# A change to a kernel

A Trainium2 kernel in raw Bass. Each change is traced through the code before it is run; then its result is given, and at the end why.

## The inputs

From the reference program:

~~~python
D_MODEL = 2048
BATCH = 1
SEQ = 256
DEPTH = 1
GRID_W = 64
NA_HEADS = 8
NA_HEAD_DIM = 128
NA_WIDTH = NA_HEADS * NA_HEAD_DIM
NA_MAX_ROWS = 8
NA_COLS = 16
S5_GROUP = 16
S5_GROUPS = 64
S5_WIDTH = S5_GROUP * S5_GROUPS
S5_STATE = 64
D_FF = 256 * (-(-8 * D_MODEL // (3 * 256)))
IN_COLS = 3 * NA_WIDTH + S5_WIDTH + 2 * D_MODEL
LN_EPS = 1e-5
DEEPNORM_ALPHA = (2.0 * DEPTH) ** 0.25
DEEPNORM_BETA = (8.0 * DEPTH) ** -0.25
kernel_name = "hybrid_natten_s5_gated_deepnorm"
_drawn_inputs = setup_inputs
def setup_inputs(seed: int = 0) -> dict:
    key = jax.random.key(seed)
    ks = jax.random.split(key, 32)
    f32 = jnp.float32
    L = DEPTH
    nrm = lambda k, shape, sc: jax.random.normal(k, shape, f32) * sc
    n = jnp.arange(S5_STATE, dtype=f32)
    return {
        "x": nrm(ks[0], (BATCH, SEQ, D_MODEL), 1.0),
        "w_in": nrm(ks[1], (L, D_MODEL, IN_COLS), D_MODEL ** -0.5),
        "b_gate": nrm(ks[2], (L, 2 * D_MODEL), 0.02),
        "na_rpb": nrm(ks[3], (L, NA_HEADS, 2 * NA_MAX_ROWS - 1, 2 * NA_COLS - 1), 0.1),
        "w_na_out": nrm(ks[4], (L, NA_WIDTH, D_MODEL), NA_WIDTH ** -0.5),
        "s5_a_re": -0.5 + nrm(ks[5], (L, 2, S5_GROUPS, S5_STATE), 0.01),
        "s5_a_im": math.pi * n + nrm(ks[6], (L, 2, S5_GROUPS, S5_STATE), 0.01),
        "s5_log_dt": jax.random.uniform(ks[7], (L, 2, S5_GROUPS), f32, math.log(1e-3), math.log(1e-1)),
        "s5_b_re": nrm(ks[8], (L, 2, S5_GROUPS, S5_STATE, S5_GROUP), (2 * S5_GROUP) ** -0.5),
        "s5_b_im": nrm(ks[9], (L, 2, S5_GROUPS, S5_STATE, S5_GROUP), (2 * S5_GROUP) ** -0.5),
        "s5_c_re": nrm(ks[10], (L, 2, S5_GROUPS, S5_GROUP, S5_STATE), (2 * S5_STATE) ** -0.5),
        "s5_c_im": nrm(ks[11], (L, 2, S5_GROUPS, S5_GROUP, S5_STATE), (2 * S5_STATE) ** -0.5),
        "s5_d": nrm(ks[12], (L, S5_GROUPS, S5_GROUP), 1.0),
        "w_glu": nrm(ks[13], (L, S5_WIDTH, S5_WIDTH), S5_WIDTH ** -0.5),
        "b_glu": nrm(ks[14], (L, S5_WIDTH), 0.02),
        "w_s5_out": nrm(ks[15], (L, S5_WIDTH, D_MODEL), S5_WIDTH ** -0.5),
        "w_out": nrm(ks[16], (L, D_MODEL, D_MODEL), DEEPNORM_BETA * D_MODEL ** -0.5),
        "ln1_g": 1.0 + nrm(ks[17], (L, D_MODEL), 0.02),
        "ln1_b": nrm(ks[18], (L, D_MODEL), 0.02),
        "w_ffn_gate": nrm(ks[19], (L, D_MODEL, D_FF), D_MODEL ** -0.5),
        "w_ffn_up": nrm(ks[20], (L, D_MODEL, D_FF), D_MODEL ** -0.5),
        "w_ffn_down": nrm(ks[21], (L, D_FF, D_MODEL), DEEPNORM_BETA * D_FF ** -0.5),
        "ln2_g": 1.0 + nrm(ks[22], (L, D_MODEL), 0.02),
        "ln2_b": nrm(ks[23], (L, D_MODEL), 0.02),
    }
def setup_inputs(seed=0):
    import zlib
    import numpy as np
    out = dict(_drawn_inputs(seed))
    spreads = {}
    factors = {'b_gate': 52.792,
     'na_rpb': 8.0,
     's5_a_re': 64.0,
     's5_a_im': 60.592,
     's5_log_dt': 62.0,
     's5_b_re': 64.0,
     's5_b_im': 64.0,
     's5_c_re': 64.0,
     's5_c_im': 64.0,
     'b_glu': 56.612,
     'ln1_g': 2.712,
     'ln1_b': 2.726,
     'ln2_g': 8.015,
     'ln2_b': 8.153}
    for name, (base, spread) in spreads.items():
        noise = np.random.default_rng([zlib.crc32(name.encode()), seed]).standard_normal(out[name].shape)
        drawn = base * np.exp(spread * noise) if base else spread * noise
        out[name] = __import__('jax').numpy.asarray(drawn.astype(out[name].dtype))
    for name, factor in factors.items():
        out[name] = (out[name] * factor).astype(out[name].dtype)
    return out
~~~

## The kernel

This version passes the check below. Parts that the changes do not touch are left out, as marked.

~~~python
from contextlib import ExitStack
import numpy as np
import concourse.bass as bass
from concourse import mybir
F32 = mybir.dt.float32
F32R = mybir.dt.float32r
I32 = mybir.dt.int32
ALU = mybir.AluOpType
ACT = mybir.ActivationFunctionType
AX = mybir.AxisListType
P = 128
T = 256
TT = T // P
D = 2048
KD = D // P
HEADS = 8
DH = 128
GRID_W = 64
ROWS = T // GRID_W
NA_ROWS = 8
WIN = 16
# ... lines 22 to 27 left out
DFF = 5632
KF = DFF // P
# ... lines 30 to 36 left out
HC = 1024
RAW = 4
SPL = 3
PER_F = 12
TILES = 8
Q = 4
NB = T // Q
# ... lines 44 to 46 left out
BAND, SHIFT = 160, 96
TOK = np.arange(T).reshape(ROWS, GRID_W).T.reshape(-1)
# ... lines 49 to 55 left out
H_WO = H_S5O + KD
H_FF = H_WO + 4 * (KD // 2)
H_DN = H_FF + 4 * KF
H_END = H_DN + 4 * (KF // 2)
# ... lines 60 to 62 left out
N_WO = N_S5O + KD
N_FF = N_WO + 8
N_DN = N_FF + 2 * KF
U_ORDER = [(0, 0), (1, 0), (2, 0), (0, 1), (1, 1), (2, 1)] + [(n, h) for n in range(3, KS) for h in range(2)]
FF_ORDER = [(0, 0), (1, 0), (2, 0), (3, 0), (0, 1), (1, 1), (2, 1), (3, 1), (4, 0), (4, 1), (5, 0), (5, 1)]
LN2_DVE, LN2_POOL = [0, 1, 2, 4, 5, 6], [3, 7]
LN2_BANKS = (0, 1, 2, 3, 6, 7)
U_EVAC = [i + LAG for i, (_, h) in enumerate(U_ORDER) if h == 1]
EXP_C = [1 / 2, 1 / 6, 1 / 24, 1 / 120, 1 / 720, 1 / 5040]
SIN_C = [-1 / 6, 1 / 120, -1 / 5040, 1 / 362880, -1 / 39916800, 1 / 6227020800]
COS_C = [-1 / 2, 1 / 24, -1 / 720, 1 / 40320, -1 / 3628800, 1 / 479001600]
# ... lines 74 to 79 stand in the diff
    with ctx:
        B0 = (nc.sbuf_base + 63) // 32 * 32
        def at(name, shape, dt, kb):
            return nc.alloc_sbuf_tensor_at(name, shape, dt, offset=B0 + int(kb * 1024))
        def sem(name):
            return ctx.enter_context(nc.semaphore(name))
        raw = at("raw", [P, RAW, HC], F32, 0)
        whi = at("whi", [P, SPL, HC], F32R, 16)
        wlo = at("wlo", [P, SPL, HC], F32R, 28)
        act16 = at("act16", [P, KD, 2, T], F32R, 40)
        ident = at("ident", [P, P], F32, 72)
        col = at("col", [P, 80], F32, 72.75)
        stats = at("stats", [P, TT, 4, 6], F32, 73.125)
        lnm = at("lnm", [P, TT, 8], F32, 73.375)
# ... lines 94 to 99 left out
        vout = at("vout", [P, TT, 512], F32, 122)
# ... lines 101 to 124 left out
        vcur = at("vcur", [P, 2, TT, DH], F32, 206.25)
        qk = at("qk", [P, 2, 2, T], F32, 208.25)
        bm = at("bm", [P, 2, TT, BAND], F32, 212.25)
        S = at("S", [P, TT, T + SHIFT], F32, 214.75)
        PT = at("PT", [P, TT, BAND], F32, 217.5)
        sm = at("sm", [P, 4, TT], F32, 220.25)
        act8b = at("act8b", [P, KS, 2, T], F32R, 130)
        mid = at("mid", [P, KF, 2, T], F32R, 74)
        hp = at("hp", [P, TT, D], F32, 162)
        lnrow = at("lnrow", [P, 2, D], F32, 178)
# ... lines 135 to 140 stand in the diff
        usum = at("usum", [P, 2, T], F32, 204)
        ps = [ctx.enter_context(nc.psum_tensor(f"bank{i}", [P, 512], F32)) for i in range(8)]
        VB, YB, AB, WB = 3, 5, 6, 7
        u_dram = nc.dram_tensor("u_dram", [P, KS, T], F32, kind="Internal").ap()
        lam_dram = nc.dram_tensor("lam_dram", [Q - 1, 2 * KS, 2, 4, 2 * NS], F32, kind="Internal").ap()
        lag_dram = nc.dram_tensor("lag_dram", [P, 7 * 32], F32, kind="Internal").ap()
        v_dram = nc.dram_tensor("v_dram", [T, NW], F32, kind="Internal").ap()
        raw_landed = [sem(f"raw_landed{i}") for i in range(RAW)]
        hi_ready, lo_ready, w_used = sem("hi_ready"), sem("lo_ready"), sem("w_used")
        uv_copied, loop_copied, res_added = sem("uv_copied"), sem("loop_copied"), sem("res_added")
# ... lines 151 to 182 left out
        stat_ready, sqrt_loaded, var_ready, sd_ready, ln_step, norm_ready = (
            sem(n) for n in ("stat_ready", "sqrt_loaded", "var_ready", "sd_ready", "ln_step", "norm_ready"))
        hT_odd, norm_second = sem("hT_odd"), sem("norm_second")
        hT_psum, hT_f32, hT_hi, hT_lo, h_step = (sem(n) for n in ("hT_psum", "hT_f32", "hT_hi", "hT_lo", "h_step"))
# ... lines 187 to 196 left out
        def bank_of(n):
            if n < N_V:
                return n
            if n < N_LOOP:
                return (0, 1, 2, 5)[n - N_V]
            if n < N_NA1:
                return n % 3
            if n < N_WO:
                return (0, 1, 2, 3, 4, 7)[(n - N_NA1) % 6]
            if n < N_FF:
                return (5, 6, 4, 7, 0, 1, 2, 3)[n - N_WO]
            if n < N_DN:
                return (n - N_FF) % 6
            return (6 + n - N_DN) % 8
        def bank_before(n):
            return next((o for o in range(n - 1, -1, -1) if bank_of(o) == bank_of(n)), None)
        def taken(n):
# ... lines 214 to 217 left out
            if n < N_WO:
                return x_summed, n - N_NA1 + 1
            if n < N_FF:
                return res_added, n - N_WO + 1
            if n < N_DN:
                return (g_silu, mid_ready)[(n - N_FF) % 2], (n - N_FF) // 2 + 1
            return res_added, 8 + n - N_DN + 1
        def in_blocks(v):
            return v.rearrange("p (j r b) -> p j r b", j=Q, r=ROWS)
        def from_tokens(v):
            return v.rearrange("p (b j r) -> p j r b", j=Q, r=ROWS)
        def in_tokens(v):
# ... lines 230 to 235 stand in the diff
            return (ga if o < 4 else gs)[:, 2 * f + o % 2, :]
        @block.sync
        def _(sp):
            def load(m, c):
                if not (isinstance(m, int) and 12 * m + c < RAW):
# ... lines 241 to 254 left out
            def stage_bias(f):
                sp.dma_start(bm[:, f % 2, :, :], bias[f, :, :].rearrange("p (t n) -> p t n", t=TT)
# ... lines 257 to 275 left out
            sp.dma_start(col[:, :], cols).then_inc(col_landed, 16)
# ... lines 277 to 314 left out
            for c in range(H_NA1, H_S5O + KD):
                if c == H_S5O:
                    sp.wait_ge(ys_lo, 2)
                if c in (H_S5O, H_S5O + 2, H_S5O + 4, H_S5O + 6):
                    b = slice(256 * (c - H_S5O), 256 * (c - H_S5O) + 512)
                    sp.dma_start(hp[:, :, b], xtok[:, b].rearrange("(t p) n -> p t n", p=P)).then_inc(xtok_landed, 16)
                if c in (H_S5O + 8, H_S5O + 11):
                    n = (c - H_S5O - 8) // 3
                    sp.dma_start(lnrow[:, n, :], lnrows[n:n + 1, :].to_broadcast([P, D])).then_inc(ln1_landed, 16)
# ... lines 324 to 327 left out
            c0 = H_FF + 4
# ... lines 329 to 332 left out
            sp.dma_start(lnrow[:, 0, :], lnrows[2:3, :].to_broadcast([P, D])).then_inc(ln2_landed, 16)
            sp.dma_start(lnrow[:, 1, 1536:D], lnrows[3:4, 1536:D].to_broadcast([P, 512])).then_inc(ln2_landed, 16)
# ... lines 335 to 340 left out
            for n, i in enumerate(LN2_DVE):
                sp.wait_ge(ln2_dve, n + 1)
                t, b = i // 4, slice(i % 4 * 512, i % 4 * 512 + (256 if i == LN2_DVE[5] else 512))
                sp.dma_start(out[t * P:(t + 1) * P, b], hp[:, t, b]).then_inc(stored, 16)
            t, b = LN2_DVE[5] // 4, slice(LN2_DVE[5] % 4 * 512 + 256, LN2_DVE[5] % 4 * 512 + 512)
            sp.wait_ge(ln2_dve, 7)
            sp.dma_start(out[t * P:(t + 1) * P, b], hp[:, t, b]).then_inc(stored, 16)
# ... lines 348 to 350 left out
        def _(pool):
            pool.memset(ident[:, :], 0.0).then_inc(const_step, 1)
# ... lines 353 to 360 left out
            pool.memset(lnm[:, :, 7:8], 1.0).then_inc(ones_ready, 1)
# ... lines 362 to 423 left out
            pool.wait_ge(hT_psum, 8)
# ... lines 425 to 440 left out
        def _(act):
            def split_hi(m, c):
                act.wait_ge(raw_landed[c % RAW], 48 * m + 16 * (c // RAW + 1))
                if not (isinstance(m, int) and 12 * m + c < SPL):
                    act.wait_ge(w_used, 12 * m + (c - SPL + 1))
                act.activation(whi[:, c % SPL, :], raw[:, c % RAW, :], ACT.Copy).then_inc(hi_ready, 1)
# ... lines 447 to 450 left out
            def turn_sign(f):
                act.wait_ge(bs_staged, 16 * f + 16)
                act.activation(bs[:, 1, :, :], bs[:, 1, :, :], ACT.Copy, scale=-1.0).then_inc(bs_turned, 1)
            def keep_lam():
                act.wait_ge(lam_turned, 1)
                v = ps[WB][:, :].rearrange("p (a r n) -> p a r n", a=2, r=2)
                for r in range(2):
                    act.activation(lamT[:, :, :, r, :], v[:, :, r, :].rearrange("p a (g n) -> p a g n", g=2), ACT.Copy,
                                   scale=(1.0, -1.0)[r]).then_inc(lam_kept, 1)
# ... lines 460 to 470 left out
            def decay_row(f):
# ... lines 472 to 476 left out
                act.activation(rr[:, :, 1:NB], r4[:, TILES * f:TILES * f + TILES].rearrange("p (t o) -> p t o", o=1)
                               .to_broadcast([P, TILES, NB - 1]), ACT.Copy).then_inc(r_ready, 1)
            def mirror(f):
                h = NB // 2
                act.wait_ge(tab_ready, 2 * f + 2)
                act.activation(ef[:, 0, :, 0:h], ef[:, 0, :, NB - 1:h - 1:-1], ACT.Copy).then_inc(e_mirror, 1)
                act.activation(ef[:, 2, :, 0:h], ef[:, 2, :, NB - 1:h - 1:-1], ACT.Copy, scale=-1.0).then_inc(e_mirror, 1)
                act.wait_ge(e_mirror, 2 * f + 2)
                act.activation(ef[:, 1::2, :, :].rearrange("p e t n -> p e (t n)"),
                               ef[:, 2:3, :, :].rearrange("p e t n -> p e (t n)").to_broadcast([P, 2, TILES * NB]), ACT.Copy,
                               scale=-1.0).then_inc(e_ready, 1)
            def keep_lags(f):
# ... lines 489 to 491 left out
                act.activation(lags[:, :, :].rearrange("p m n -> p (m n)"), ps[WB][:, 0:224], ACT.Copy).then_inc(w_evac, 1)
# ... lines 493 to 496 left out
            def cross_in(t, c):
                act.wait_ge(w_used, c + 1)
                act.activation(in_blocks(u[:, t, :]), from_tokens(ps[bank_of(N_U + t)][:, T:2 * T]), ACT.Copy).then_inc(in_cross, 1)
            act.dma_start(scratch[:, 0:3, :], params).then_inc(par_landed, 16)
            for i in range(XP):
                act.wait_ge(x_landed[i], 16)
                act.activation(act16[:, 2 * i:2 * i + 2, 0, :], xraw[:, 2 * i:2 * i + 2, :], ACT.Copy).then_inc(x_hi, 1)
                if i < 2:
                    act.wait_ge(raw_landed[0] if i else half_landed, 16)
                    act.activation(whi[:, 0, 512 * i:512 * i + 512], raw[:, 0, 512 * i:512 * i + 512], ACT.Copy
                                   ).then_inc(hi_ready if i else half_hi, 1)
# ... lines 508 to 535 left out
            def softmax_norm(f):
                act.wait_ge(sum_inv, f + 1)
                for t in range(TT):
                    act.activation(S[:, t, 0:BAND], S[:, t, 0:BAND], ACT.Copy, scale=sm[:, 3, t:t + 1]).then_inc(p_ready, 1)
# ... lines 540 to 544 left out
            def pt_copy(f):
# ... lines 546 to 548 left out
                act.activation(PT[:, :, :], ps[AB][:, :].rearrange("p (t n) -> p t n", t=TT)[:, :, 0:BAND], ACT.Copy).then_inc(pt_ready, 1)
            def attn_hi(f):
                act.wait_ge(pv_done, f + 1)
                act.activation(act8a[:, f, 0, :], ps[AB][:, 0:T], ACT.Copy).then_inc(att_hi, 1)
            def loop_copy(f, o):
                act.wait_ge(w_used, PER_F * f + (H_LOOP + 2 * o + 2))
                if o < 2 and f >= 2:
                    act.wait_ge(sc_ready, f - 1)
                act.activation(loop_home(f, o), ps[bank_of(N_LOOP + o)][:, T:2 * T], ACT.Copy).then_inc(loop_cross, 1)
            for f in range(HEADS):
                for j in range(PER_F):
# ... lines 560 to 569 left out
                    if f == 0:
                        if j == 0:
                            mirror(0)
                        if j == 1:
                            act.wait_ge(w_used, H_V + 16)
                            act.wait_ge(v_stored[0], 16)
                            for t in range(TT):
                                act.activation(vout[:, t, :], ps[bank_of(N_V + 2 + t)][:, :], ACT.Copy).then_inc(uv_copied, 1)
# ... lines 578 to 602 left out
            def cross(n, used):
                act.wait_ge(w_used, used)
# ... lines 605 to 614 left out
                act.activation(xsum[:, k % 4, :], ps[bank_of(n)][:, T:2 * T], ACT.Copy).then_inc(x_cross, 1)
            act.wait_ge(col_landed, 16)
            for j in range(8):
# ... lines 618 to 628 left out
                if j in (2, 3):
                    b = j - 2
                    act.wait_ge(gelu_done, b + 1)
                    act.activation(act8b[:, 4 * b:4 * b + 4, 0, :], u[:, 4 * b:4 * b + 4, :], ACT.Copy).then_inc(ys_hi, 1)
# ... lines 633 to 636 left out
                if j >= 4:
                    for t in (2 * j - 8, 2 * j - 7):
                        g = ga[:, t, :]
                        act.activation(g, g, ACT.Sigmoid, bias=col[:, t:t + 1]).then_inc(ga_sig, 1)
# ... lines 641 to 646 left out
            def glu_split(t):
                act.wait_ge(glu_y, t + 1)
                act.activation(in_tokens(act8b[:, t, 0, :]), from_blocks(u[:, t, :]), ACT.Copy).then_inc(glu_hi, 1)
            def mix_split(t):
                act.wait_ge(mix_ready, t + 1)
                act.activation(act16[:, t, 0, :], ga[:, t, :], ACT.Copy).then_inc(mix_hi, 1)
            for j in range(8):
                split_hi(0, H_GLU + j)
                t = 8 + j
                act.activation(ga[:, t, :], ga[:, t, :], ACT.Sigmoid, bias=col[:, t:t + 1]).then_inc(ga_sig, 1)
# ... lines 657 to 662 left out
            for j in range(8):
# ... lines 664 to 670 left out
                if j == 3:
                    act.wait_ge(w_used, H_NA2)
# ... lines 673 to 675 left out
                for t in (2 * j, 2 * j + 1):
                    act.activation(gs[:, t, :], gs[:, t, :], ACT.Sigmoid, bias=col[:, 16 + t:17 + t]).then_inc(gs_sig, 1)
            for j in range(KD):
                split_hi(0, H_S5O + j)
# ... lines 680 to 682 left out
            for j in range(32):
                split_hi(0, H_WO + j)
                if j < LAG_P:
                    cross(N_WO - LAG_P + j, H_WO - LAG_P + j + 1)
                if j < LAG_P + 1:
                    mix_split(KD - LAG_P - 1 + j)
            def load_sqrt(e):
                if e > 0:
                    act.wait_ge(sqrt_loaded, e)
                act.activation(lnm[:, 0, 5:6], eps1[:, :], ACT.Sqrt).then_inc(sqrt_loaded, 1)
            def mid_split_hi(n, b):
                act.wait_ge(mid_ready, n + 1)
                act.activation(mid[:, bass.ds(n, 1), 0, :], ev2[:, b:b + 1, :], ACT.Copy).then_inc(mid_hi, 1)
            def cross_gate(m, i, b, c):
                act.wait_ge(w_used, 12 * m + (H_FF + c + 1))
                act.activation(gsum[:, b, :], ps[bank_of(N_FF + 2 * i)][:, T:2 * T], ACT.Copy).then_inc(g_cross, 1)
            def cross_up(n, i, b, used):
                act.wait_ge(w_used, used)
                if not isinstance(n, int) or n >= 2:
                    act.wait_ge(mid_ready, n - 1)
                act.activation(usum[:, b, :], ps[bank_of(N_FF + (2 * i + 1) % 6)][:, T:2 * T], ACT.Copy).then_inc(u_cross, 1)
            def gate(n, i, b):
                act.wait_ge(g_summed, n + 1)
                if not isinstance(n, int) or n >= 3:
                    act.wait_ge(mid_ready, n - 2)
                act.activation(ev[:, i, :], gsum[:, b, :], ACT.Silu).then_inc(g_silu, 1)
# ... lines 709 to 737 stand in the diff
                    cross_gate(0, 0, 0, 4)
                if c == 7:
                    gate(0, 0, 0)
                    cross_up(0, 0, 0, H_FF + 6)
                if c == 8:
                    mid_split_hi(0, 0)
                    cross_gate(0, 1, 1, 6)
                if c == 9:
                    gate(1, 1, 1)
                    cross_up(1, 1, 1, H_FF + 8)
# ... lines 748 to 751 left out
            def ff(m, p, count=3):
                for i in range(count):
                    for q in range(4):
                        split_hi(m, H_FF + 4 * i + q)
                        if q == 0:
                            gate(3 * m + i - 1, (i - 1) % 3, (p + i + 1) % 2)
                        if q == 1:
                            cross_up(3 * m + i - 1, (i - 1) % 3, (p + i + 1) % 2, 12 * m + (H_FF + 4 * i))
# ... lines 760 to 764 left out
            with act.Fori(1, KF // 6) as m:
                ff(2 * m, 0)
                ff(2 * m + 1, 1)
            ff(KF // 3, 0, KF % 3)
            for c in range(4):
                split_hi(0, H_DN + c)
# ... lines 771 to 780 left out
            act.wait_ge(ln_step, 4)
            root(1, 0)
            for t in range(TT):
# ... lines 784 to 786 left out
                act.activation(mrow[0:2, t, :], ps[4][0:2, t * P:(t + 1) * P], ACT.Copy).then_inc(mrow_ready, 1)
                act.wait_ge(ln_step, 6 + 2 * t)
                v = hp[:, t, 1536:D]
                act.activation(v, v, ACT.Identity, scale=lnm[:, t, 2:3], bias=lnm[:, t, 6:7]).then_inc(ln2_norm, 1)
                if t == 0:
                    root(1, 1)
            for n, i in enumerate(LN2_POOL):
                t, b = i // 4, slice(i % 4 * 512, i % 4 * 512 + 512)
                act.wait_ge(ln2_pool, n + 1)
                act.dma_start(out[t * P:(t + 1) * P, b], hp[:, t, b]).then_inc(pool_stored, 16)
        @block.vector
        def _(dve):
            def split_lo(m, c):
                dve.wait_ge(hi_ready, 12 * m + (c + 1))
                dve.tensor_tensor(wlo[:, c % SPL, :], raw[:, c % RAW, :], whi[:, c % SPL, :].bitcast(F32), ALU.subtract
                                  ).then_inc(lo_ready, 1)
            def low(o, full, hi, s):
                dve.tensor_tensor(o, full, hi.bitcast(F32), ALU.subtract).then_inc(s, 1)
# ... lines 805 to 929 left out
            def form_b(f, part):
                br, bi = (bt[:, i:i + 1, :, :].to_broadcast([P, 2, TILES, NS]) for i in range(2))
                rows = lrow[:, :, :, :, :].rearrange("p d q r n -> p r (d q) n")
                first = pt[:, :, :].rearrange("p (r a) n -> p r (a n)", r=2)
                w = wb[:, :, :, :].rearrange("p r t n -> p r (t n)")
                if part == 0:
# ... lines 936 to 941 left out
                    dve.tensor_tensor(pt[:, :, :].rearrange("p (r a) (b n) -> p r (a b) n", r=2, n=NS), br, rows, ALU.mult).then_inc(bp_prod, 1)
                    dve.tensor_tensor(tmp[:, :, 0:512].rearrange("p r (t n) -> p r t n", n=NS), bi, rows[:, ::-1, :, :], ALU.mult).then_inc(bp_prod, 1)
# ... lines 944 to 949 left out
            def table(f):
                rows = base[:, TILES * f:TILES * f + TILES, :]
# ... lines 952 to 998 left out
            for i in range(XP):
                dve.wait_ge(x_hi, i + 1)
                low(act16[:, 2 * i:2 * i + 2, 1, :], xraw[:, 2 * i:2 * i + 2, :], act16[:, 2 * i:2 * i + 2, 0, :], x_lo)
                if i < 2:
                    b = slice(512 * i, 512 * i + 512)
                    dve.wait_ge(hi_ready if i else half_hi, 1)
# ... lines 1005 to 1007 left out
            for j in range(3, H_V + LAG):
                split_lo(0, j)
                if j in U_EVAC:
                    t = U_EVAC.index(j)
                    dve.wait_ge(in_cross, t + 1)
                    dve.tensor_tensor(in_blocks(u[:, t, :]), from_tokens(ps[bank_of(N_U + t)][:, 0:T]), in_blocks(u[:, t, :]), ALU.add).then_inc(uv_copied, 1)
                parameters(j)
            for j in range(LAG, 16):
# ... lines 1016 to 1023 left out
                if j == 8 + LAG:
                    dve.wait_ge(w_used, H_V + 8)
                    for t in range(TT):
                        dve.tensor_copy(vout[:, t, :], ps[bank_of(N_V + t)][:, :]).then_inc(uv_copied, 1)
# ... lines 1028 to 1079 left out
            def loop_add(f, o):
                v = loop_home(f, o)
                dve.wait_ge(loop_cross, 6 * f + o + 1)
                dve.tensor_tensor(v, ps[bank_of(N_LOOP + o)][:, 0:T], v, ALU.add).then_inc(loop_copied, 1)
# ... lines 1084 to 1113 left out
            def add_cross(n):
                k = n - N_NA1
                dve.wait_ge(x_cross, k + 1)
                dve.tensor_tensor(xsum[:, k % 4, :], ps[bank_of(n)][:, 0:T], xsum[:, k % 4, :], ALU.add).then_inc(x_summed, 1)
# ... lines 1118 to 1185 left out
            def add_residual(n, h, t, b):
                if b == 3 and t == 0:
                    dve.wait_ge(first_row, 1 if n < N_DN else 2)
                else:
                    dve.wait_ge(w_used, h + 1)
                v = hp[:, t, b * 512:(b + 1) * 512]
                dve.scalar_tensor_tensor(out=v, in0=v, scalar=ALPHA, in1=ps[bank_of(n)][:, :], op0=ALU.mult, op1=ALU.add
                                         ).then_inc(res_added, 1)
            def block_stats(n, t, b):
                dve.wait_ge(*taken(n))
                dve.bn_stats(stats[:, t, b, :], hp[:, t, b * 512:(b + 1) * 512]).then_inc(stat_ready, 1)
            def times_gain(t, b):
                v = hp[:, t, b * 512:(b + 1) * 512]
                dve.wait_ge(stat_ready, 8 + 2 * b + t + 1)
                dve.tensor_tensor(v, v, lnrow[:, 0, b * 512:(b + 1) * 512], ALU.mult).then_inc(ln2_gain, 1)
            def variance(ln, t):
                dve.wait_ge(stat_ready, 8 * ln + 7 + t)
                dve.bn_aggr(lnm[:, t, 0:2], stats[:, t, :, :].rearrange("p a b -> p (a b)")).then_inc(var_ready, 1)
            def scale_shift(ln, t):
                o = 6 if ln else 3
                dve.wait_ge(sd_ready, 2 * ln + t + 1)
                dve.reciprocal(lnm[:, t, 2:3], lnm[:, t, 4:5]).then_inc(ln_step, 1)
                dve.wait_ge(ln_step, 4 * ln + 2 * t + 1)
                dve.scalar_tensor_tensor(out=lnm[:, t, o:o + 1], in0=lnm[:, t, 0:1], scalar=-1.0, in1=lnm[:, t, 2:3],
                                         op0=ALU.mult, op1=ALU.mult).then_inc(ln_step, 1)
            for j in range(32):
                split_lo(0, H_WO + j)
# ... lines 1213 to 1218 left out
                if j % 8 == 1 and j > 8:
                    for t in range(TT):
                        b = j // 8 - 1
                        residual(N_WO + 2 * b + t, H_WO + 8 * b + 7, t, b)
            def normalise(b, rows):
# ... lines 1224 to 1258 stand in the diff
                        split_lo(m, H_FF + 4 * i + q)
                        if q == 1:
                            up(3 * m + i - 1, (i - 1) % 3, (p + i + 1) % 2)
                        if q == 3:
                            gate_sum(3 * m + i, i, (p + i) % 2)
                            mid_low(3 * m + i - 1, (i - 1) % 3)
            def gate_sum(n, i, b):
                dve.wait_ge(g_cross, n + 1)
                dve.tensor_tensor(gsum[:, b, :], ps[bank_of(N_FF + 2 * i)][:, 0:T], gsum[:, b, :], ALU.add
                                  ).then_inc(g_summed, 1)
            def up(n, i, b):
                dve.wait_ge(u_cross, n + 1)
                dve.tensor_tensor(usum[:, b, :], ps[bank_of(N_FF + (2 * i + 1) % 6)][:, 0:T], usum[:, b, :], ALU.add
# ... lines 1272 to 1275 left out
            def mid_low(n, r):
                dve.wait_ge(mid_hi, n + 1)
                low(mid[:, bass.ds(n, 1), 1, :], ev2[:, r:r + 1, :], mid[:, bass.ds(n, 1), 0, :], mid_lo)
            for c in range(4, 12):
                split_lo(0, H_FF + c)
# ... lines 1281 to 1297 left out
            def dn_evac(b):
                for t in range(TT):
                    residual(N_DN + 2 * b + t, H_DN + 22 * b + 21, t, b)
            for c in range(4 * (KF // 2)):
                split_lo(0, H_DN + c)
                if c == 1:
                    up(KF - 1, (KF - 1) % 3, (KF - 1) % 2)
                if c == 3:
                    mid_low(KF - 1, (KF - 1) % 3)
# ... lines 1307 to 1313 left out
            residual(N_DN + 6, H_DN + 87, 0, 3)
            variance(1, 0)
            scale_shift(1, 0)
            residual(N_DN + 7, H_DN + 87, 1, 3)
            variance(1, 1)
            for n, i in enumerate(LN2_DVE):
                t, b = i // 4, slice(i % 4 * 512, i % 4 * 512 + 512)
# ... lines 1321 to 1324 left out
                for h in range(2 if n == 5 else 1):
                    w = 256 if n == 5 else 512
                    v = hp[:, t, b.start + h * w:b.start + (h + 1) * w]
                    dve.scalar_tensor_tensor(out=v, in0=v, scalar=lnm[:, t, 2:3], in1=ps[LN2_BANKS[n]][:, h * w:(h + 1) * w],
                                             op0=ALU.mult, op1=ALU.add).then_inc(ln2_dve, 1)
        @block.tensor
        def _(pe):
            def wait_split(m, c):
                pe.wait_ge(lo_ready, 12 * m + (c + 1))
            def prod_w(m, c, act, k0, kn, bank, start, stop, ready=None):
                s = c % SPL
                for i in range(kn):
                    if ready:
                        ready(k0 + i)
                    both = act[:, k0 + i, :, :].rearrange("p h n -> p (h n)")
                    pe.matmul(bank[:, :], whi[:, s, i * P:(i + 1) * P], both, start=start and i == 0, stop=stop and i == kn - 1)
                for i in range(kn):
                    mm = pe.matmul(bank[:, 0:T], wlo[:, s, i * P:(i + 1) * P], act[:, k0 + i, 0, :], start=False,
                                   stop=stop and i == kn - 1, skip_group_check=True)
                mm.then_inc(w_used, 1)
            def prod_b(c, act, k0, banks, start, stop):
                s = c % SPL
                for n in range(2 * TT):
                    t, i = n % 2, n // 2
                    hi, lo = (w[:, s, i * 512:(i + 1) * 512] for w in (whi, wlo))
                    a = act[:, k0 + i, 0, t * P:(t + 1) * P]
                    b = act[:, k0 + i, 1, t * P:(t + 1) * P]
                    pe.matmul(banks[t][:, :], a, hi, start=start and i == 0, stop=False)
# ... lines 1353 to 1359 stand in the diff
                        s = c % SPL
# ... lines 1361 to 1366 stand in the diff
                            pe.matmul(banks[t][:, :], a, hi, start=False, stop=False)
                            pe.matmul(banks[t][:, :], a, lo, start=False, stop=False)
# ... lines 1369 to 1376 stand in the diff
                o = bank_before(n)
                if o is not None:
                    pe.wait_ge(*taken(o))
            def x_split(kt):
                if kt % 2 == 0:
                    pe.wait_ge(x_lo, kt // 2 + 1)
                if kt == 4:
                    wait_split(0, 0)
            def keep_busy(bank, count):
                for i in range(count):
                    pe.matmul(bank[:, 0:T], S[:, 0, 0:P], S[:, 0, 0:T], start=True, stop=True)
            pe.wait_ge(warm_ready, 1)
            keep_busy(ps[7], 7)
            for j, (n, h) in enumerate(U_ORDER):
# ... lines 1391 to 1396 left out
                prod_w(0, j, act16, 8 * h, 8, ps[bank_of(N_U + n)], h == 0, h == 1,
                       x_split if n == 0 else None)
            def turn_lam():
# ... lines 1400 to 1402 left out
                for i in range(4):
                    mm = pe.transpose(ps[WB][:, i * P:(i + 1) * P],
                                      lp[:, i % 2, i // 2 * 2:i // 2 * 2 + 2, :].rearrange("p n g -> p (n g)"), ident[:, :])
                mm.then_inc(lam_turned, 1)
            def blocks(f):
# ... lines 1408 to 1413 left out
                for d in range(2):
                    for r in range(2):
                        for q in range(4):
                            c = cp[:, f % 2, r, 4 * d + q, 0:Q, :]
                            mm = pe.matmul(ps[WB][32 * q:32 * q + 32, (0 if d else 96):(128 if d else 224)], bs[:, r, 4 * d + q, :],
                                           c[:, ::-1, :] if d else c, start=d == 0 and r == 0, stop=d == 1 and r == 1,
                                           skip_group_check=True)
                mm.then_inc(w_round, 1)
            def s5_in(f):
# ... lines 1423 to 1428 left out
                for first in range(2):
                    for n in range(8):
                        q, r = n // 2, n % 2
                        o = r * 4 * NB + q * NB
                        for d in range(2):
                            g = slice(64, 128) if first != d else slice(0, 64)
                            ut = u4[g, f % 2, q, ::-1] if d else u4[g, f % 2, q, :]
                            mm = pe.matmul(ps[VB + d][g, o:o + NB], wb[g, r, 4 * d + q, :], ut, start=True, stop=True)
                            if first == 1 and n == 7:
                                mm.then_inc(v_ready, 1)
            def s5_out(f, d):
# ... lines 1440 to 1450 left out
                for j in range(Q):
                    for r in range(2):
                        for q in range(4):
                            s = sb[:, d, r, q * NB:q * NB + NB - 1]
                            lo = j * NB + (0 if d else 1)
                            mm = pe.matmul(ps[YB][32 * q:32 * q + 32, lo:lo + NB - 1],
                                           cp[:, f % 2, r, 4 * d + q, Q - j if d else j + 1, :], s[:, ::-1] if d else s,
                                           start=False, stop=d == 1 and j == Q - 1 and r == 1, skip_group_check=True)
                mm.then_inc(y_done, 1)
            def scores(f):
# ... lines 1461 to 1463 left out
                for t in range(TT):
                    mm = pe.matmul(ps[AB][:, t * BAND:(t + 1) * BAND], qk[:, f % 2, 0, t * P:(t + 1) * P],
                                   qk[:, f % 2, 1, t * SHIFT:t * SHIFT + BAND],
                                   start=True, stop=True)
                mm.then_inc(sc_ready, 1)
            def transposes(f):
# ... lines 1470 to 1474 left out
                mm = pe.transpose(ps[AB][:, BAND + P:BAND + T], flat[:, T + P:2 * T], ident[:, :])
                mm.then_inc(tr_ready, 1)
            def attend(f):
                pe.wait_ge(pt_ready, f + 1)
                pe.wait_ge(v_staged[f % 2], 16 * (f // 2) + 16)
                for b in range(TT):
                    mm = pe.matmul(ps[AB][:, SHIFT * b:SHIFT * b + BAND], vcur[:, f % 2, b, :], PT[:, b, :], start=b == 0, stop=b == TT - 1,
                                   skip_group_check=True)
                mm.then_inc(pv_done, 1)
# ... lines 1484 to 1522 left out
            def last_head(kt):
                if kt == HEADS - 1:
                    pe.wait_ge(att_lo, HEADS)
            for j in range(24):
# ... lines 1527 to 1535 left out
                prod_w(0, h, act8b if 8 <= j < 16 else act8a, 0, 8, ps[bank_of(n)], True, True,
                       last_head if j == 0 else None)
            for j in range(KD):
# ... lines 1539 to 1542 left out
                prod_w(0, H_S5O + j, act8b, 0, 8, ps[bank_of(N_S5O + j)], True, True)
            for j in range(32 - SPL):
                n = N_WO + 2 * (j // 8)
                if j % 8 == 0:
                    wait_bank(n)
                    wait_bank(n + 1)
                wait_split(0, H_WO + j)
# ... lines 1550 to 1587 stand in the diff
                        n = N_FF + 2 * i + q // 2
                        if q % 2 == 0:
                            pe.wait_ge(g_silu if q == 0 else mid_ready, 3 * m + (i - 2))
                        wait_split(m, H_FF + 4 * i + q)
                        prod_w(m, H_FF + 4 * i + q, act16, 8 * (q % 2), 8, ps[bank_of(n)], q % 2 == 0, q % 2 == 1)
            with pe.Fori(1, KF // 3) as m:
                ff(m)
            ff(KF // 3, KF % 3)
            def turn_shift(t):
                pe.wait_ge(ln_step, 6 + 2 * t)
                pe.transpose(ps[4][0:2, t * P:(t + 1) * P], lnm[:, t, 6:8], ident[:, :]).then_inc(ln2_turned, 1)
            for j in range(4 * (KF // 2) - SPL):
                b, i = divmod(j, KF // 2)
                n = N_DN + 2 * b
                if i == 0:
                    wait_bank(n)
                    wait_bank(n + 1)
                wait_split(0, H_DN + j)
# ... lines 1606 to 1612 stand in the diff
                t, b = i // 4, slice(i % 4 * 512, i % 4 * 512 + 512)
                if n == 3:
                    turn_shift(1)
                pe.wait_ge(mrow_ready, t + 1)
                pe.matmul(ps[LN2_BANKS[n]][:, :], mrow[:, t, :], lnrow[:, 1, b], start=True, stop=True).then_inc(ln2_row, 1)
def kernel(**inputs):
# ... lines 1619 to 1628 left out
    q, k, v, u, g1, g2 = np.split(w, [NW, 2 * NW, 3 * NW, 3 * NW + SW, 3 * NW + SW + D], axis=1)
# ... lines 1630 to 1633 left out
    ff = np.concatenate([kind_a(a["w_ffn_gate"][0]).reshape(KF, 2, P, HC),
                         kind_a(a["w_ffn_up"][0]).reshape(KF, 2, P, HC)], axis=1).reshape(-1, P, HC)
    ff[0:12] = ff[[2 * n + h for n, h in FF_ORDER]]
# ... lines 1637 to 1654 left out
    bias = np.full((HEADS, 2, GRID_W, TT, ROWS, GRID_W), -1e30, np.float32)
    for t in range(TT):
        for rl in range(2):
            row = NA_ROWS - 1 - (2 * t + rl)
            for qc in range(GRID_W):
                c0 = min(max(qc - WIN // 2, 0), GRID_W - WIN)
                bias[:, rl, qc, t, :, c0:c0 + WIN] = rpb[:, row:row + ROWS, c0 - qc + WIN - 1:c0 - qc + 2 * WIN - 1]
    bias = bias.transpose(0, 3, 1, 2, 4, 5).reshape(HEADS, T, T)[:, TOK][:, :, TOK]
    bias = np.stack([bias[:, t * P:(t + 1) * P, t * SHIFT:t * SHIFT + BAND] for t in range(TT)], axis=2).reshape(HEADS, P, TT * BAND)
# ... lines 1664 to 1677 left out
~~~

## The check

Each version is built for the chip and then run in the instruction-level simulator with its race detector on. The run must end, and the outputs must be finite and agree with the reference within bounds. A version can fail by a data race, a semaphore race, a deadlock, NaN or inf, wrong values, a read of memory that it has not written, or a refusal by the build. The simulator fills memory that was never written with NaN and refuses most reads of bytes that still belong to an earlier tile.

## Change 1, to the kernel above

~~~diff
--- before.py
+++ after.py
@@ -74,6 +74,7 @@
 MAGIC = 12582912.0
 LN2_HI, LN2_LO = 0.693359375, -2.12194440e-4
 TWO_PI = [6.28125, 0.0019340515136718750, 1.2556659146753e-06]
+PART_ACT, PART_DVE = (2, 6, 8, 10), (2, 2, 4, 6)
 ROWS_N = tuple((d, j, j if d else Q - 1 - j) for d in range(2) for j in range(Q) if (j if d else Q - 1 - j) > 0)
 def build(nc, wstream, xT, xtok, b_rows, b_states, c_rows, params, bias, cols, lnrows, out):
     ctx = ExitStack()
@@ -135,6 +136,7 @@
         ev = at("ev", [P, 4, T], F32, 194)
         ev2 = at("ev2", [P, 4, T], F32, 198)
         hT = at("hT", [P, 2, 2, T], F32, 202)
+        hTq = at("hTq", [P, 2, 4, P], F32, 202)
         mrow = at("mrow", [P, TT, P], F32, 206.25)
         xsum = at("xsum", [P, 4, T], F32, 202)
         gsum = at("gsum", [P, 2, T], F32, 202)
@@ -230,6 +232,10 @@
             return v.rearrange("p (b j r) -> p b j r", j=Q, r=ROWS)
         def from_blocks(v):
             return v.rearrange("p (j r b) -> p b j r", j=Q, r=ROWS)
+        def part_home(m, i):
+            if m == 1:
+                return ps[5][:, i * P:(i + 1) * P]
+            return ps[4 + i // 2 * 2 + m // 2][:, i % 2 * P:(i % 2 + 1) * P]
         def loop_home(f, o):
             if o < 2:
                 return qk[:, f % 2, o, :]
@@ -709,29 +715,52 @@
             def root(ln, t):
                 act.wait_ge(var_ready, 2 * ln + t + 1)
                 act.activation(lnm[:, t, 4:5], lnm[:, t, 1:2], ACT.Sqrt, bias=eps1[:, :]).then_inc(sd_ready, 1)
+            def normalise_last(t):
+                v = hp[:, t, 1536:D]
+                act.activation(v, v, ACT.Identity, scale=lnm[:, t, 2:3], bias=lnm[:, t, 3:4]).then_inc(norm_second, 1)
+            def gain_part(m, i):
+                k = 4 * (m % 2) + i
+                act.wait_ge(hT_psum, m + 1)
+                if m >= 2:
+                    act.wait_ge(hT_lo, m - 1)
+                act.activation(hTq[:, m % 2, i, :], part_home(m, i), ACT.Identity, scale=col[:, 40 + k:41 + k],
+                               bias=col[:, 56 + k:57 + k]).then_inc(hT_f32, 1)
+            def part_hi(m):
+                t, k0 = m // 2, 4 * (m % 2)
+                act.wait_ge(hT_f32, PART_ACT[m])
+                act.wait_ge(hT_odd, PART_DVE[m])
+                act.activation(act16[:, k0:k0 + 4, 0, t * P:(t + 1) * P], hTq[:, m % 2, :, :], ACT.Copy).then_inc(hT_hi, 1)
             act.wait_ge(const_step, 2)
             load_sqrt(0)
             root(0, 0)
             for c in range(2):
                 split_hi(0, H_FF + c)
+            for i in range(2):
+                gain_part(0, i)
+            part_hi(0)
+            for i in range(3):
+                gain_part(1, i)
             root(0, 1)
-            def normalise_second(b):
-                v = hp[:, 1, b * 512:(b + 1) * 512]
-                act.activation(v, v, ACT.Identity, scale=lnm[:, 1, 2:3], bias=lnm[:, 1, 3:4]).then_inc(norm_second, 1)
-            act.wait_ge(ln_step, 4)
-            normalise_second(1)
-            for g in range(8):
+            gain_part(1, 3)
+            part_hi(1)
+            split_hi(0, H_FF + 2)
+            for m in (2, 3):
+                for i in range(2):
+                    gain_part(m, i)
+                part_hi(m)
+            for t in range(TT):
+                normalise_last(t)
+            for g in range(4, 8):
                 t = 2 * g
                 act.wait_ge(hT_psum, g + 1)
-                if g >= 2:
-                    act.wait_ge(hT_lo, g - 1)
+                act.wait_ge(hT_lo, g - 1)
                 act.activation(hT[:, g % 2, 0, :], ps[4 + g % 2][:, 0:T], ACT.Identity, scale=col[:, 40 + t:41 + t],
                                bias=col[:, 56 + t:57 + t]).then_inc(hT_f32, 1)
-                act.wait_ge(hT_f32, g + 1)
-                act.wait_ge(hT_odd, g + 1)
+                act.wait_ge(hT_f32, PART_ACT[3] + g - 3)
+                act.wait_ge(hT_odd, PART_DVE[3] + g - 3)
                 act.activation(act16[:, 2 * g:2 * g + 2, 0, :], hT[:, g % 2, :, :], ACT.Copy).then_inc(hT_hi, 1)
-                if g in (3, 5):
-                    split_hi(0, H_FF + 2 + (g - 3) // 2)
+                if g == 4:
+                    split_hi(0, H_FF + 3)
             for c in range(4, 12):
                 split_hi(0, H_FF + c)
                 if c == 6:
@@ -1224,35 +1253,57 @@
                 for t in rows:
                     v = hp[:, t, b * 512:(b + 1) * 512]
                     dve.tensor_scalar(v, v, lnm[:, t, 2:3], lnm[:, t, 3:4], ALU.mult, ALU.add).then_inc(norm_ready, 1)
+            def gain_part(m, i):
+                k = 4 * (m % 2) + i
+                dve.wait_ge(hT_psum, m + 1)
+                if m >= 2:
+                    dve.wait_ge(hT_lo, m - 1)
+                dve.tensor_scalar(hTq[:, m % 2, i, :], part_home(m, i), col[:, 40 + k:41 + k], col[:, 56 + k:57 + k],
+                                  ALU.mult, ALU.add).then_inc(hT_odd, 1)
+            def part_low(m):
+                t, k0 = m // 2, 4 * (m % 2)
+                dve.wait_ge(hT_hi, m + 1)
+                low(act16[:, k0:k0 + 4, 1, t * P:(t + 1) * P], hTq[:, m % 2, :, :], act16[:, k0:k0 + 4, 0, t * P:(t + 1) * P], hT_lo)
             def gain_odd(g):
                 t = 2 * g + 1
                 dve.wait_ge(hT_psum, g + 1)
-                if g > 1:
-                    dve.wait_ge(hT_lo, g - 1)
+                dve.wait_ge(hT_lo, g - 1)
                 dve.tensor_scalar(hT[:, g % 2, 1, :], ps[6 + g % 2][:, 0:T], col[:, 40 + t:41 + t], col[:, 56 + t:57 + t],
                                   ALU.mult, ALU.add).then_inc(hT_odd, 1)
+            def pair_low(g):
+                dve.wait_ge(hT_hi, g + 1)
+                low(act16[:, 2 * g:2 * g + 2, 1, :], hT[:, g % 2, :, :], act16[:, 2 * g:2 * g + 2, 0, :], hT_lo)
             residual(N_WO + 6, H_WO + 31, 0, 3)
             variance(0, 0)
             scale_shift(0, 0)
             dve.wait_ge(ln_step, 2)
             normalise(0, [0])
-            split_lo(0, H_FF)
+            normalise(1, [0])
+            for i in (2, 3):
+                gain_part(0, i)
             residual(N_WO + 7, H_WO + 31, 1, 3)
             variance(0, 1)
-            normalise(1, [0])
+            part_low(0)
             scale_shift(0, 1)
             dve.wait_ge(ln_step, 4)
             normalise(0, [1])
-            gain_odd(0)
-            for g in range(8):
-                if g < 7:
-                    gain_odd(g + 1)
-                dve.wait_ge(hT_hi, g + 1)
-                low(act16[:, 2 * g:2 * g + 2, 1, :], hT[:, g % 2, :, :], act16[:, 2 * g:2 * g + 2, 0, :], hT_lo)
-                if g < 2:
-                    normalise(2 + g, range(TT))
-                if g in (3, 4, 6):
-                    split_lo(0, H_FF + 1 + (g - 2) // 2)
+            normalise(1, [1])
+            part_low(1)
+            for i in (2, 3):
+                gain_part(2, i)
+            part_low(2)
+            for i in (2, 3):
+                gain_part(3, i)
+            split_lo(0, H_FF)
+            part_low(3)
+            split_lo(0, H_FF + 1)
+            normalise(2, range(TT))
+            split_lo(0, H_FF + 2)
+            for g in range(4, 8):
+                gain_odd(g)
+                pair_low(g)
+                if g == 5:
+                    split_lo(0, H_FF + 3)
             def ff(m, p, count=3):
                 for i in range(count):
                     for q in range(4):
@@ -1353,7 +1404,7 @@
                     pe.matmul(banks[t][:, :], a, lo, start=False, stop=False)
                     mm = pe.matmul(banks[t][:, :], b, hi, start=False, stop=stop and i == 1)
                 mm.then_inc(w_used, 1)
-            def prod_b_rows(c0, act, k0, banks, between=None):
+            def prod_b_rows(c0, act, k0, banks, between):
                 for t in range(TT):
                     for m in range(SPL):
                         c = c0 + m
@@ -1361,6 +1412,8 @@
                         if t == 0:
                             wait_split(0, c)
                         for i in range(2):
+                            if t == 1 and 2 * m + i in between:
+                                between[2 * m + i]()
                             hi, lo = (w[:, s, i * 512:(i + 1) * 512] for w in (whi, wlo))
                             a = act[:, k0 + 2 * m + i, 0, t * P:(t + 1) * P]
                             b = act[:, k0 + 2 * m + i, 1, t * P:(t + 1) * P]
@@ -1369,8 +1422,6 @@
                             mm = pe.matmul(banks[t][:, :], b, hi, start=False, stop=m == SPL - 1 and i == 1)
                         if t == 1:
                             mm.then_inc(w_used, 1)
-                            if between and m == SPL - 2:
-                                between()
                     if t == 0:
                         mm.then_inc(first_row, 1)
             def wait_bank(n):
@@ -1550,38 +1601,77 @@
                 if j < 8:
                     pe.wait_ge(mix_lo, 2 * j + 2)
                 prod_b(H_WO + j, act16, 2 * (j % 8), [ps[bank_of(n)], ps[bank_of(n + 1)]], j % 8 == 0, j % 8 == 7)
-            prod_b_rows(H_WO + 32 - SPL, act16, 16 - 2 * SPL, [ps[bank_of(N_WO + 6)], ps[bank_of(N_WO + 7)]])
-            def h_rows(g):
-                pe.wait_ge(norm_ready, (3, 3, 5, 7)[g // 2])
-                if g >= 2:
-                    pe.wait_ge(norm_second, 1)
-                if g < 2:
-                    pe.wait_ge(res_added, 8)
+            def h_part(m):
+                t, k0 = m // 2, 4 * (m % 2)
+                pe.wait_ge(norm_ready, m + 1)
+                if m == 0:
+                    pe.wait_ge(res_added, 4)
+                if m >= 2:
+                    pe.wait_ge(hT_f32, PART_ACT[m - 2])
+                    pe.wait_ge(hT_odd, PART_DVE[m - 2])
+                for i in range(4):
+                    mm = pe.transpose(part_home(m, i), hp[:, t, (k0 + i) * P:(k0 + i + 1) * P], ident[:, :])
+                mm.then_inc(hT_psum, 1)
+            def h_pair(g):
+                if g < 6:
+                    pe.wait_ge(norm_ready, 6)
+                    pe.wait_ge(hT_f32, PART_ACT[g - 2])
+                    pe.wait_ge(hT_odd, PART_DVE[g - 2])
                 else:
-                    pe.wait_ge(hT_f32, g - 1)
-                    pe.wait_ge(hT_odd, g - 1)
+                    pe.wait_ge(norm_second, TT)
+                    pe.wait_ge(hT_f32, PART_ACT[3] + g - 5)
+                    pe.wait_ge(hT_odd, PART_DVE[3] + g - 5)
                 for e in range(2):
                     for t in range(TT):
                         mm = pe.transpose(ps[4 + 2 * e + g % 2][:, t * P:(t + 1) * P],
                                           hp[:, t, (2 * g + e) * P:(2 * g + e + 1) * P], ident[:, :])
                 mm.then_inc(hT_psum, 1)
-            def h_split(kt):
-                if kt % 2 == 0:
-                    if 2 <= kt < 8:
-                        h_rows(2 + kt // 2)
-                    pe.wait_ge(hT_lo, kt // 2 + 1)
-            pe.wait_ge(res_added, 6)
-            keep_busy(ps[0], 9)
-            for g in range(3):
-                h_rows(g)
-            for c, (o, h) in enumerate(FF_ORDER):
+            def hi_part(c, m):
+                t, k0 = m // 2, 4 * (m % 2)
+                rows = slice(t * P, (t + 1) * P)
+                o = ps[bank_of(N_FF + c)][:, :].rearrange("p (h n) -> p h n", h=2)[:, :, rows]
+                pe.wait_ge(hi_ready, H_FF + c + 1)
+                pe.wait_ge(hT_lo, m + 1)
+                for k in range(k0, k0 + 4):
+                    pe.matmul(o, whi[:, (H_FF + c) % SPL, k * P:(k + 1) * P], act16[:, k, :, rows], start=t == 0 and k == 0,
+                              stop=False, skip_group_check=True)
+            def low_part(c):
+                wait_split(0, H_FF + c)
+                for k in range(8):
+                    mm = pe.matmul(ps[bank_of(N_FF + c)][:, 0:T], wlo[:, (H_FF + c) % SPL, k * P:(k + 1) * P], act16[:, k, 0, :],
+                                   start=False, stop=False, skip_group_check=True)
+                mm.then_inc(w_used, 1)
+            def next_pair(k):
+                if k == 4:
+                    h_pair(7)
+            def h_split(k):
+                if k % 2 == 0:
+                    pe.wait_ge(hT_lo, k // 2 + 1)
+            prod_b_rows(H_WO + 32 - SPL, act16, 16 - 2 * SPL, [ps[bank_of(N_WO + 6)], ps[bank_of(N_WO + 7)]], {5: lambda: h_part(0)})
+            h_part(1)
+            pe.wait_ge(res_added, 7)
+            keep_busy(ps[0], 3)
+            for c in range(2):
+                hi_part(c, 0)
+            h_part(2)
+            h_part(3)
+            for c in range(2):
+                hi_part(c, 1)
+            for m in range(2):
+                hi_part(2, m)
+            for m in (2, 3):
+                for c in range(3):
+                    hi_part(c, m)
+            for c in range(3):
+                low_part(c)
+                h_pair(4 + c)
+            for c in range(3, len(FF_ORDER)):
+                o, h = FF_ORDER[c]
                 if h == 0:
                     wait_bank(N_FF + o)
                 wait_split(0, H_FF + c)
                 prod_w(0, H_FF + c, act16, 8 * h, 8, ps[bank_of(N_FF + o)], h == 0, h == 1,
-                       h_split if o == 0 else None)
-                if c < 2:
-                    h_rows(6 + c)
+                       next_pair if c == 3 else h_split if (o, h) == (0, 1) else None)
             def ff(m, count=3):
                 for i in range(count):
                     for q in range(4):
@@ -1606,7 +1696,7 @@
                 if b == 0:
                     pe.wait_ge(mid_lo, 2 * i + 2)
                 prod_b(H_DN + j, mid, 2 * i, [ps[bank_of(n)], ps[bank_of(n + 1)]], i == 0, i == KF // 2 - 1)
-            prod_b_rows(H_END - SPL, mid, KF - 2 * SPL, [ps[bank_of(N_DN + 6)], ps[bank_of(N_DN + 7)]], lambda: turn_shift(0))
+            prod_b_rows(H_END - SPL, mid, KF - 2 * SPL, [ps[bank_of(N_DN + 6)], ps[bank_of(N_DN + 7)]], {4: lambda: turn_shift(0)})
             pe.wait_ge(ones_ready, 1)
             pe.wait_ge(ln2_landed, 48)
             for n, i in enumerate(LN2_DVE):
~~~

### Trace

1. The hunks in order.
   - Constants `PART_ACT`, `PART_DVE`.
   - `hTq` at 202 KB, the bytes of `hT`, `xsum` and `gsum`.
   - `part_home(m, i)`: PSUM homes in banks 4 to 7.
   - ACT: `normalise_last`, `gain_part`, `part_hi`, reordered splits, groups 4 to 7 kept. Semaphores hT_psum, hT_f32, hT_odd, hT_hi, hT_lo, norm_second.
   - DVE: `gain_part`, `part_low`, `pair_low`, and a new order of normalises and splits.
   - PE: `prod_b_rows` takes a dict `between`; the callback moves from after a chunk to inside it.
   - PE: `h_part`, `h_pair`, `hi_part`, `low_part`, `next_pair` on banks 0 to 2 and 4 to 7, and a new first FF section.
   - PE: `turn_shift(0)` at key 4.

2. Counts. ACT does gain parts m=0: 2, m=1: 4, m=2: 2, m=3: 2, so hT_f32 reaches 2, 6, 8, 10. DVE does 2, 0, 2, 2, so hT_odd reaches 2, 2, 4, 6. Both match `PART_ACT` and `PART_DVE`. Each semaphore has one incrementing engine, so no threshold is met by a foreign increment.

3. Can `h_part(0)` inside `prod_b_rows` hang? It runs at t=1, 2m+i=5. It waits for norm_ready 1 and res_added 4. DVE reaches `normalise(0, [0])` after `residual(N_WO + 6)`, which waits for first_row 1, raised at the end of t=0. It also needs sd_ready 1 from ACT's `root(0, 0)`, which stands before the new splits. It is reachable. Its homes are banks 4 and 6, which held N_WO+2 and N_WO+1; res_added 4 covers both.

4. `h_part(1)`: norm_ready 2 is `normalise(1, [0])`, and hp[:, 0, 512:1024] is that block. The home is bank 5, columns 0 to 511, which held N_WO+0 and is released. ACT reads it with `gain_part(1, i)` after hT_psum 2.

5. Homes for m=2 and m=3, computed. The second return is `ps[4 + i // 2 * 2 + m // 2]`, columns `i % 2 * P`.
   - m=0: m//2=0, so i=0,1 in bank 4 and i=2,3 in bank 6.
   - m=2: m//2=1, so i=0,1 in bank 5 columns 0 to 255, and i=2,3 in bank 7 columns 0 to 255.
   - m=3: m//2=1 as well, so exactly the same places as m=2.

   Does any wait keep these apart?

6. `h_part(2)` on PE waits for norm_ready 3, hT_f32 2 and hT_odd 2. Those last two release part 0's banks, not bank 5. Is part 1 in bank 5 read by then? norm_ready 3 comes from `normalise(0, [1])`, after `scale_shift(0, 1)`, after sd_ready 2, raised by `root(0, 1)`. On ACT, `root(0, 1)` follows `gain_part(1, 0)` to `gain_part(1, 2)` in a strict FIFO, so those three are plausibly covered. `gain_part(1, 3)` is issued after `root(0, 1)`. It reads bank 5 columns 384 to 511, all partitions. `h_part(2)` writes bank 5 columns 0 to 255, all partitions, with no wait for hT_f32 6. The columns are disjoint, but the Trainium skill's PSUM page says that a TensorE write and a ScalarE read in one bank and quadrant collide at any address. Nothing orders this pair. The chain through DVE (reciprocal, shift, normalise) makes it likely that ACT has finished in time, but that is not an order.

7. `h_part(3)` follows `h_part(2)`; PE has only these two calls between the `hi_part(c, 0)` and `hi_part(c, 1)` loops. Its waits are norm_ready 4, hT_f32 `PART_ACT[1]` = 6, and hT_odd `PART_DVE[1]` = 2. Count 6 means that part 1 is read. Part 2 needs hT_f32 8 and hT_odd 4, and neither is asked for. So PE overwrites bank 5 and bank 7 columns 0 to 255 as soon as `normalise(1, [1])` is done.

8. When are the part 2 values read? ACT: `gain_part(1, 3)`, `part_hi(1)`, `split_hi(0, H_FF + 2)` and only then `gain_part(2, 0)`, which waits for hT_psum 3 and hT_lo 1. DVE: `normalise(1, [1])`, `part_low(1)` (which waits for hT_hi 2) and only then `gain_part(2, 2)`. These readers wait for hT_psum 3, raised by `h_part(2)`; the count 4 by `h_part(3)` is not waited for before the part 2 reads. Could another edge close it? norm_ready 4 is earlier on the DVE queue than `gain_part(2, 2)`, and nothing that PE waits for before `h_part(3)` lies after a part 2 read. The four writes of part 3 and the four reads of part 2 are therefore unordered on the same bytes. If the write wins, which is the likely timing, part 2 takes columns 4 to 7 of hp's blocks for columns 0 to 3, and the values are wrong as well.

9. The rest, briefly. `h_pair(4)` uses banks 4 and 6 and waits for part 2's counts; `h_pair(5)` uses 5 and 7 and waits for part 3's. That pattern fits part 2 sitting in 4/6, which the printed formula does not give. With the formula, banks 4 and 6 hold only part 0 and are long free, and bank 5/7 readers are covered by 10 and 6.

10. Accumulation in `hi_part`: start only at t=0, k=0, which clears the bits of the whole bank; the t=1 columns then find clear bits and overwrite, then accumulate. `low_part` adds to columns 0 to 255. Banks 0, 1, 2 need N_WO+4, +5, +6, covered by res_added 7. Bank 3 is covered by `wait_bank`.

11. Deadlock in the remainder. `hi_part(2, m)` needs `split_hi(0, H_FF + 2)`, which needs w_used H_FF, given at the end of `prod_b_rows`. `low_part(0)` needs `split_lo(0, H_FF)`, which stands after gain parts 3, fed by `h_part(3)`. norm_ready 6 is given before DVE's group 4. norm_second 2 is given before ACT's group 4. The chunk H_FF+3 is split at g=4 and g=5, before `h_pair(7)` is needed by group 7. No cycle appears. Key 4 for `turn_shift(0)` lands at m=2, i=0, the same place as after chunk m=1.

12. Weighing. No build refusal, hang or semaphore confusion was found ahead of the normalisation. The first fault met is in PSUM: `h_part(2)` against `gain_part(1, 3)` in bank 5, unordered, then `h_part(3)` over the part 2 values in banks 5 and 7, with no wait for their readers on any schedule. A race detector should report this before the wrong numbers reach the comparison. The forecast is a data race.

Verdict before the run: it fails with a data race (chance of passing: 3 in 100).

### Result

The version failed with a data race.

~~~text
PsumBankConflict: PSUM bank conflict (core 0): PE WRITE(bank5) and the earlier Activation READ(bank5) both use PSUM bank 5, partitions 0-31, and nothing orders them: the earlier instruction is Activation instruction #522 and engine PE is only synchronized with Activation instructions through #521.
Prior Instruction I-2488 : ACT Activation wait:S[hT_psum]>=2 out=[dt.float32@hTq_101_set+896:[[1024, 128], [1, 128]]] in=[dt.float32@bank5_set+384:[[512, 128], [1, 128]], dt.float32@col_54_set+63:[[80, 128], [1, 1]], dt.float32@col_54_set+47:[[80, 128], [1, 1]], 0] func=ActivationFunctionType.Identity  update:S[hT_f32]++1
Current Instruction I-10036 :  PE Matmult wait:S[hT_odd]>=2 out=[dt.float32@bank5_set:[[512, 128], [1, 128]]] in=[dt.float32@ident_53_set:[[128, 128], [1, 128]], dt.float32@hp_96_set+2048:[[4096, 128], [1, 128]]] start_tensor_calc=True stop_tensor_calc=True is_transpose=True tile_size=(128, 128) tile_position=(0, 0) 
~~~

## Why change 1 failed

Another version passed the same check. Against the failing version:

~~~diff
--- before.py
+++ after.py
@@ -235,7 +235,7 @@
         def part_home(m, i):
             if m == 1:
                 return ps[5][:, i * P:(i + 1) * P]
-            return ps[4 + i // 2 * 2 + m // 2][:, i % 2 * P:(i % 2 + 1) * P]
+            return ps[4 + i // 2 * 2 + m % 2][:, i % 2 * P:(i % 2 + 1) * P]
         def loop_home(f, o):
             if o < 2:
                 return qk[:, f % 2, o, :]
@@ -1382,13 +1382,14 @@
         def _(pe):
             def wait_split(m, c):
                 pe.wait_ge(lo_ready, 12 * m + (c + 1))
-            def prod_w(m, c, act, k0, kn, bank, start, stop, ready=None):
+            def prod_w(m, c, act, k0, kn, bank, start, stop, ready=None, parts=False):
                 s = c % SPL
                 for i in range(kn):
                     if ready:
                         ready(k0 + i)
                     both = act[:, k0 + i, :, :].rearrange("p h n -> p (h n)")
-                    pe.matmul(bank[:, :], whi[:, s, i * P:(i + 1) * P], both, start=start and i == 0, stop=stop and i == kn - 1)
+                    pe.matmul(bank[:, :], whi[:, s, i * P:(i + 1) * P], both, start=start and i == 0, stop=stop and i == kn - 1,
+                              skip_group_check=parts)
                 for i in range(kn):
                     mm = pe.matmul(bank[:, 0:T], wlo[:, s, i * P:(i + 1) * P], act[:, k0 + i, 0, :], start=False,
                                    stop=stop and i == kn - 1, skip_group_check=True)
@@ -1671,7 +1672,7 @@
                     wait_bank(N_FF + o)
                 wait_split(0, H_FF + c)
                 prod_w(0, H_FF + c, act16, 8 * h, 8, ps[bank_of(N_FF + o)], h == 0, h == 1,
-                       next_pair if c == 3 else h_split if (o, h) == (0, 1) else None)
+                       next_pair if c == 3 else h_split if (o, h) == (0, 1) else None, o < 3)
             def ff(m, count=3):
                 for i in range(count):
                     for q in range(4):
~~~

The message names `gain_part(1, 3)` on ACT, reading bank5+384, and the first transpose of `h_part(2)` on PE: its input hp+2048 is t=1, k=0, and its output is bank5 from column 0.

For m=2, `part_home` gives `ps[4 + i // 2 * 2 + m // 2]`, so i=0 lands in 4+0+1 = bank 5, where part 1 lives.

`h_part(2)` waits for `PART_ACT[0]` = 2 and `PART_DVE[0]` = 2, which release part 0 in banks 4 and 6. Part 1 is released only at hT_f32 6. Through norm_ready 3 the chain reaches `root(0, 1)`, which ACT issues just before `gain_part(1, 3)`; hence synchronized through #521 while the reader is #522.

The rule is the PSUM page's: a TensorE write and a ScalarE read must not meet in one bank and quadrant, whatever the columns. The message applies the same rule.

The repair's `m % 2` puts part 2 in banks 4 and 6 and part 3 in 5 and 7, which the existing waits release, so it is a cure. The `skip_group_check=parts` lines do not touch this pair.

A chip would be exposed too: the page gives a collision as an error with wrong data, and `h_part(3)` also overwrites part 2's values in banks 5 and 7 with no wait for their readers (not run).

The trace in hindsight. The forecast was right, by the real cause. Step 6 decided it: bank 5, no wait for hT_f32 6, and `root(0, 1)` as the last ordered point, which is exactly #521 against #522.

Step 7 is false in "as soon as `normalise(1, [1])` is done": `h_part(3)` also needs hT_f32 6, as that step itself lists.

The result settles step 6. The second fault, in steps 7 and 8, was never reached; the passing version does not have it, since parts 2 and 3 no longer share homes. Step 12's "No build refusal" is borne out, since the simulator ran, but what the added `skip_group_check=parts` answers is unsettled by the message.

To carry over. When a rewritten pipeline computes its PSUM homes by formula, tabulate bank and columns for every part, and check that each reuse waits for the last reader of that same bank, not for the part the wait's index suggests.
